# A change to a kernel

A Trainium2 kernel in Tile. Each change is traced through the code before it is run; then its result is given, and at the end why.

## The inputs

From the reference program:

~~~python
D_MODEL = 1024
BATCH = 1
SEQ = 256
DEPTH = 2
N_MIXERS = 3
DEEPNORM_ALPHA = (2.0 * DEPTH) ** 0.25
DEEPNORM_BETA = (8.0 * DEPTH) ** -0.25
LN_EPS = 1e-5
NEG_INF = -1e30
CONV_KERNEL = 31
SHORT_KERNEL = 3
NSA_HEADS = 16
NSA_KV_HEADS = 4
NSA_GROUP = NSA_HEADS // NSA_KV_HEADS
HEAD_DIM = D_MODEL // NSA_HEADS
CMP_BLOCK = 32
CMP_STRIDE = 16
SLC_BLOCK = 64
SLC_TOP_N = 16
SLC_FORCED_LOCAL = 2
FORCE_BONUS = 1e4
WINDOW = 512
PHI_HIDDEN = 2 * HEAD_DIM
NSA_QBLK = 64
NSA_IN_COLS = NSA_HEADS * HEAD_DIM + 6 * NSA_KV_HEADS * HEAD_DIM + 3 * NSA_HEADS
D_FF = 2816
N_EXPERTS = 8
TOP_K = 2
D_FF_EXPERT = 3584
kernel_name = "hybrid_conformer_shortconv_nsa_moe_deepnorm"
_drawn_inputs = setup_inputs
def setup_inputs(seed: int = 0) -> dict:
    key = jax.random.key(seed)
    ks = iter(jax.random.split(key, 40))
    f32 = jnp.float32
    D, dh = D_MODEL, HEAD_DIM
    nA, nB, nC = _count(N_MIXERS, 0), _count(N_MIXERS, 1), _count(N_MIXERS, 2)
    nDense, nMoE = _count(2, 0), _count(2, 1)
    def nrm(shape, scale):
        return jax.random.normal(next(ks), shape, f32) * scale
    def gain(shape):
        return 1.0 + nrm(shape, 0.02)
    beta = DEEPNORM_BETA
    return {
        "x": nrm((BATCH, SEQ, D), 1.0),
        "ln_mix_g": gain((DEPTH, D)),
        "ln_mix_b": nrm((DEPTH, D), 0.02),
        "ln_ffn_g": gain((DEPTH, D)),
        "ln_ffn_b": nrm((DEPTH, D), 0.02),
        "conf_w_in": nrm((nA, D, 2 * D), D ** -0.5),
        "conf_w_dw": nrm((nA, CONV_KERNEL, D), CONV_KERNEL ** -0.5),
        "conf_b_dw": nrm((nA, D), 0.02),
        "conf_ln_g": gain((nA, D)),
        "conf_ln_b": nrm((nA, D), 0.02),
        "conf_w_out": nrm((nA, D, D), beta * D ** -0.5),
        "sc_w_in": nrm((nB, D, 3 * D), D ** -0.5),
        "sc_w_conv": nrm((nB, SHORT_KERNEL, D), SHORT_KERNEL ** -0.5),
        "sc_w_out": nrm((nB, D, D), beta * D ** -0.5),
        "nsa_w_in": nrm((nC, D, NSA_IN_COLS), D ** -0.5),
        "nsa_pe_k": nrm((nC, CMP_BLOCK, dh), 0.1),
        "nsa_pe_v": nrm((nC, CMP_BLOCK, dh), 0.1),
        "nsa_wk1": nrm((nC, CMP_BLOCK * dh, PHI_HIDDEN), (CMP_BLOCK * dh) ** -0.5),
        "nsa_wk2": nrm((nC, PHI_HIDDEN, dh), PHI_HIDDEN ** -0.5),
        "nsa_wv1": nrm((nC, CMP_BLOCK * dh, PHI_HIDDEN), (CMP_BLOCK * dh) ** -0.5),
        "nsa_wv2": nrm((nC, PHI_HIDDEN, dh), PHI_HIDDEN ** -0.5),
        "nsa_w_out": nrm((nC, D, D), beta * D ** -0.5),
        "ffn_w_gate": nrm((nDense, D, D_FF), D ** -0.5),
        "ffn_w_up": nrm((nDense, D, D_FF), D ** -0.5),
        "ffn_w_down": nrm((nDense, D_FF, D), beta * D_FF ** -0.5),
        "moe_w_router": nrm((nMoE, D, N_EXPERTS), D ** -0.5),
        "moe_w_gate": nrm((nMoE, N_EXPERTS, D, D_FF_EXPERT), D ** -0.5),
        "moe_w_up": nrm((nMoE, N_EXPERTS, D, D_FF_EXPERT), D ** -0.5),
        "moe_w_down": nrm((nMoE, N_EXPERTS, D_FF_EXPERT, D), beta * D_FF_EXPERT ** -0.5),
    }
def setup_inputs(seed=0):
    import zlib
    import numpy as np
    out = dict(_drawn_inputs(seed))
    spreads = {}
    factors = {'conf_b_dw': 4.2, 'conf_ln_g': 8.0, 'conf_ln_b': 6.562}
    for name, (base, spread) in spreads.items():
        noise = np.random.default_rng([zlib.crc32(name.encode()), seed]).standard_normal(out[name].shape)
        drawn = base * np.exp(spread * noise) if base else spread * noise
        out[name] = __import__('jax').numpy.asarray(drawn.astype(out[name].dtype))
    for name, factor in factors.items():
        out[name] = (out[name] * factor).astype(out[name].dtype)
    return out
~~~

## The kernel

This version passes the check below. Parts that the changes do not touch are left out, as marked.

~~~python
import numpy as np
from contextlib import ExitStack
import concourse.bass as bass
import concourse.bacc as bacc
import concourse.tile as tile
from concourse import bass_utils, mybir
from concourse.bass import ds
from concourse.masks import make_identity
F32 = mybir.dt.float32
F32R = mybir.dt.float32r
I32 = mybir.dt.int32
AF = mybir.ActivationFunctionType
ALU = mybir.AluOpType
AX = mybir.AxisListType
PSUM = bass.MemoryType.PSUM
P = 128
D = 1024
KD = D // P
T = 256
NB = T // P
DEPTH = 2
ALPHA = (2.0 * DEPTH) ** 0.25
EPS = 1e-5
CK = 31
SK = 3
DFF = 2816
NF = DFF // P
NE = 8
DFE = 3584
NCH = DFE // 512
CAP = 128
FAR = 1.0e6
BIG = 3.0e38
NVEC = CK + 3 + SK
RAW = 5
RAW2 = 2
LENT = {2: 0, 12: 2}
HALF = CAP // 2
ROWS = 17
AHEAD = 4
RING = ((0, 4), (1, 4))
TURN = (0, 1) * 4
HL = 8
N_PE = [6, 6, 7, 7, 7, 7, 7, 11]
N_POOL = [3, 3, 3, 3, 3, 3, 3, 0]
PE_TAPS = [list(range(2, 2 + n)) for n in N_PE]
POOL_TAPS = [list(range(CK - n, CK)) for n in N_POOL]
DG = 15
HELD = 2
HOOK = 3
EARLY = (4, 5, 6)
FREED = {0: 1, 1: 1, 6: 1}
JOIN = 4
SPLIT = 3
RW = [[2, 4], [0, 6], 3, 2]
ZW = [10, 2]
PRE0 = 4
N_WARM = [9, 3, 3]
class Stream:
    def __init__(self, nc, hlp, fill, total, then):
        self.nc, self.hlp, self.fill, self.total, self.then = nc, hlp, fill, total, then
        self.raw, self.hl = {}, {}
        self.nload = self.nprep = self.nfree = 0
        self.sub = nc.vector
    def load(self, src, n=1):
        for _ in range(n):
            if self.nload == self.total:
                self.then.load(src)
                continue
            t = src()
            for s in [slice(0, 1024), slice(1024, 2048)] if self.nload == 0 else [slice(0, 2048)]:
                self.fill(self.nload, t[:, s], s)
            self.raw[self.nload] = (t, src)
            self.nload += 1
    def done(self, n=1):
        self.nfree += n
        self.prep(self.nfree + HL)
    def prep(self, upto, parts=1):
        nc = self.nc
        while self.nprep < min(upto, 2 * self.total):
            i, c = divmod(self.nprep, 2)
            t, src = self.raw[i]
            g = TURN[self.nprep % HL]
            w = self.hlp.tile([P, 2, 1024], F32R, tag="w%d" % g, name="w", bufs=dict(RING)[g])
            self.hl[self.nprep] = w
            self.hl.pop(self.nprep - HL, None)
            n = 1024 // parts
            for m in range(parts):
                d, s = slice(m * n, (m + 1) * n), slice(c * 1024 + m * n, c * 1024 + (m + 1) * n)
                nc.scalar.copy(w[:, 0, d], t[:, s])
                self.sub.tensor_sub(w[:, 1, d], t[:, s], w[:, 0, d].bitcast(F32))
            self.nprep += 1
            if c == 1:
                del self.raw[i]
                self.load(src)
    def w(self, i, c0, n):
        w = self.hl[2 * i + c0 // 1024]
        s = slice(c0 % 1024, c0 % 1024 + n)
        return w[:, 0, s], w[:, 1, s]
class Tiles:
    def __init__(self, nc, hlp, fill, total):
        self.nc, self.hlp, self.fill, self.total = nc, hlp, fill, total
        self.raw, self.hl, self.dropped = {}, {}, []
        self.nload = self.nprep = self.nfree = 0
        self.sub = nc.vector
    def load(self, src, n=1):
        for _ in range(n):
            if self.nload < self.total:
                t, i = src(), self.nload
                for s in self.pieces(i):
                    self.fill(i, t[:, s], s)
                self.raw[i] = (t, src)
                self.nload += 1
    def pieces(self, i):
        if i == self.total - 1:
            return [slice(c * 1024 + m * 512, c * 1024 + (m + 1) * 512) for m in range(2) for c in range(2)]
        return [slice(0, 1024), slice(1024, 2048)] if i == 0 else [slice(0, 2048)]
    def part(self, s):
        i = self.nprep // 2
        if i not in self.hl:
            self.hl[i] = [self.hlp.tile([P, 2048], F32R, tag="w%d" % g, name=n, bufs=b)
                          for (g, b), n in zip(RING, ("wh", "wl"))]
        t, (h, l) = self.raw[i][0], self.hl[i]
        self.nc.scalar.copy(h[:, s], t[:, s])
        self.sub.tensor_sub(l[:, s], t[:, s], h[:, s].bitcast(F32))
        if s.stop == 2048:
            src = self.raw.pop(i)[1]
            if src not in self.dropped:
                self.load(src)
    def prep_half(self):
        c = self.nprep % 2
        self.part(slice(c * 1024, (c + 1) * 1024))
        self.nprep += 1
    def prep(self, upto):
        while self.nprep < 2 * min(upto, self.total):
            if self.nprep % 2:
                self.prep_half()
            elif self.nprep == 2 * self.total - 2:
                for s in self.pieces(self.total - 1):
                    self.part(s)
                self.nprep += 2
            else:
                self.part(slice(0, 2048))
                self.nprep += 2
    def done(self):
        self.hl.pop(self.nfree)
        self.nfree += 1
        self.prep(self.nfree + AHEAD)
    def w(self, i, c0, n):
        s = slice(c0, c0 + n)
        return self.hl[i][0][:, s], self.hl[i][1][:, s]
def build(nc, tc, a, out):
    with ExitStack() as ctx:
        pool = lambda n, b=1, **k: ctx.enter_context(tc.tile_pool(name=n, bufs=b, **k))
        rawp, hlp = pool("raw", RAW), pool("hl")
        cp, sp, xp, keep = pool("const"), pool("small", 4), pool("x", 1), pool("keep")
        ps = {}
        def banks(c, **n):
            for k, v in n.items():
                ps[k] = c.enter_context(tc.tile_pool(name="ps" + k, bufs=v, space=PSUM))
        ctx.enter_context(tc.manual_schedule())
        def bankA():
            return ps["A"].tile([P, 512], F32, tag="A", name="A")
        def bankB():
            return ps["B"].tile([P, 512], F32, tag="B", name="B")
        def bankT():
            return ps["T"].tile([P, 512], F32, tag="T", name="T")
# ... lines 168 to 190 left out
        def fill(i, t, s):
            nc.sync.dma_start(t, a[order[i][0]][order[i][1]][:, s])
        def moe_fill(i, t, s):
            k, e, c, hf = moe_order[i]
            nc.sync.dma_start(t, a[k][e, c, hf][:, s])
        def blocks(i):
            t = xp.tile([P, NB, D], F32, tag="x%d" % i, name="x")
            return [t[:, b, :] for b in range(NB)]
        x = blocks(0)
        ones = cp.tile([P, P], F32, name="ones")
        nc.vector.memset(ones, 1.0)
        mhalf = cp.tile([P, 1], F32, name="mhalf")
# ... lines 203 to 207 left out
        ring = lambda p, t="raw": lambda: p.tile([P, 2048], F32, tag=t, name="raw")
        ms = Tiles(nc, hlp, moe_fill, len(moe_order))
        st = Stream(nc, hlp, fill, len(order), ms)
        st.load(ring(rawp))
        mr = cp.tile([P, 2, D], F32, tag="misc", name="misc")
# ... lines 213 to 221 left out
        ident = cp.tile([P, P], F32, name="ident")
        make_identity(nc, ident)
        rev = cp.tile([P, NE], F32, name="rev")
        nc.gpsimd.iota(rev, pattern=[[-1, NE]], base=NE, channel_multiplier=0,
                       allow_small_or_imprecise_dtypes=True)
        iota = cp.tile([P, CAP], F32, name="iota")
# ... lines 228 to 233 left out
        def next_lnv(rows=False):
            i = len(lnv)
            gb = cp.tile([P, 2, D], F32, tag="ln", name="ln")
            g, bb = gb[:, 0, :], gb[:, 1, :]
            for t, j in ((g, 2 * i), (bb, 2 * i + 1)):
                v = a["lnv"][j:j + 1, :]
                if rows:
                    nc.sync.dma_start(t[0:1, :], v)
                else:
                    nc.sync.dma_start(t, v.partition_broadcast(P).rearrange("p a d -> p (a d)"))
            lnv.append((g, bb))
        def spread(t, h):
            pt = bankT()
            nc.tensor.matmul(pt, ones[0:1, :], t[0:1, h], start=True, stop=True)
            nc.scalar.copy(t[:, h], pt)
        def acc3(out, lhs, rhs, first, last):
            nc.tensor.matmul(out, lhs[0], rhs[0], start=first, stop=False)
            nc.tensor.matmul(out, lhs[0], rhs[1], start=False, stop=False)
            nc.tensor.matmul(out, lhs[1], rhs[0], start=False, stop=last)
        def table(func):
            nc.scalar.activation(mhalf, mhalf, func)
            nc.gpsimd.memset(mhalf, -0.5)
        def warm(bk, n):
            for _ in range(n):
                nc.tensor.matmul(bk[:, 0:P], ones, ones, start=True, stop=True)
        def split(dst_h, dst_l, src):
            nc.scalar.copy(dst_h, src)
            nc.vector.tensor_sub(dst_l, src, dst_h.bitcast(F32))
        def cut(xt, k, b=None):
            s = slice(0, T) if b is None else slice(b * P, (b + 1) * P)
            return xt[0][:, k, s], xt[1][:, k, s]
        halves = [slice(0, 512), slice(512, 1024)]
        def moments(s):
            mv = sp.tile([P, 2], F32, tag="mv", name="mv")
            nc.vector.bn_aggr(mv, s)
            ve = sp.tile([P, 1], F32, tag="ve", name="ve")
            nc.vector.tensor_scalar(ve, mv[:, 1:2], EPS, None, op0=ALU.add)
            rs = sp.tile([P, 1], F32, tag="rs", name="rs")
            nc.gpsimd.tensor_tensor(rs, ve, mhalf, op=ALU.pow)
            return mv[:, 0:1], rs
        def new_stats(n):
            return sp.tile([P, n, 6], F32, tag="bn%d" % n, name="bn")
        def layer_norm(r, s, dst, i):
            mu, rs = moments(s)
            g, bb = lnv[i]
            for h in halves:
                nc.vector.scalar_tensor_tensor(r[:, h], r[:, h], mu, g[:, h], op0=ALU.subtract, op1=ALU.mult)
                nc.vector.scalar_tensor_tensor(dst[:, h], r[:, h], rs, bb[:, h], op0=ALU.mult, op1=ALU.add)
        def ln_tiles():
            return rows_r, new_stats(2)
        def ln_half(xb, bk, h, r, s):
            nc.vector.scalar_tensor_tensor(r[:, halves[h]], xb[:, halves[h]], ALPHA, bk[h],
                                           op0=ALU.mult, op1=ALU.add)
            nc.vector.bn_stats(s[:, h, :], r[:, halves[h]])
        after = {}
        def ln_finish(r, s, i, b):
            if b == 0:
                after[i] = blocks((i + 1) % 2)
            layer_norm(r, s, after[i][b], i)
            return after[i][b]
        def post_ln(xb, bk, i, b):
            r, s = ln_tiles()
            for h in range(2):
                ln_half(xb, bk, h, r, s)
            return ln_finish(r, s, i, b)
        def transpose_half(src, k0, bank=bankT):
            pt = bank()
            for j in range(4):
                nc.tensor.transpose(pt[:, j * P:(j + 1) * P], src[:, (k0 + j) * P:(k0 + j + 1) * P], ident)
            return pt.rearrange("p (k t) -> p k t", k=4)
        def transpose_split(src, b, xt, bank=bankT, ks=(0, 4)):
            for k0 in ks:
                pt = transpose_half(src, k0, bank)
                s = (slice(None), slice(k0, k0 + 4), slice(b * P, (b + 1) * P))
                split(xt[0][s], xt[1][s], pt)
        def new_xt(p):
            return tuple(p.tile([P, KD, T], F32R, tag=t, name=t, bufs=1) for t in ("xth", "xtl"))
        def rows_mm(i, kk, lhs, bk, first, last):
            for h in range(2):
                acc3(bk[h], lhs, st.w(i, kk * D + h * 512, 512), first, last)
        def project(base, xt, xs, i, mid, early, last, part=None):
            eager = part is not None
            ys = [None, None]
# ... lines 317 to 353 left out
        def lead(base, n, pool, xt):
            tm = {}
            def block(b, bank, post=None, hook=lambda: None):
                for t in range(n):
                    bk = bank()[:, 0:2 * P]
                    for k in range(KD):
                        acc3(bk, cut(xt, k, b), st.w(base + t, k * 2 * P, 2 * P), k == 0, k == KD - 1)
                        if k == HOOK and t == n - 1:
                            hook()
                        if b == NB - 1 and k == KD // 2 - 1:
                            st.done()
                    tm[t, b] = pool.tile([P, 2 * P], F32, tag="tm", name="tm", bufs=2 * n)
                    nc.scalar.copy(tm[t, b], bk)
                    if b == NB - 1 and t >= 1:
                        post(t - 1)
                    if b == NB - 1:
                        st.done()
                if b == NB - 1:
                    post(n - 1)
            def place(t, i, dst):
                for b in range(NB):
                    nc.tensor.transpose(dst[:, b * P:(b + 1) * P], tm[t, b][:, i * P:(i + 1) * P], ident)
            return block, place
        def small(n, shape, dt=F32):
            return cp.tile(shape, dt, tag=n, name=n)
        def pair(n, shape):
            return [small(n + str(b), shape) for b in range(NB)]
# ... lines 381 to 383 left out
        def scope(name, **nb):
            c = ExitStack()
            p = c.enter_context(tc.tile_pool(name=name, bufs=2))
            banks(c, **nb)
            return c, p
# ... lines 389 to 398 left out
        upad = ap.tile([P, KD, T + CK - 1], F32, name="upad", bufs=1)
        nc.gpsimd.memset(upad[:, :, 0:CK - 1], 0.0)
        ctok = [rows_r, xp.tile([P, D], F32, tag="x1", name="ctok")]
        def conv_diag(f):
            dgs = []
            for j in PE_TAPS[f]:
                dg = ap.tile([P, P], F32, tag="dg", name="dg", bufs=DG)
                nc.scalar.mul(dg, ident, vec[:, f, j:j + 1])
                dgs.append(dg)
            return dgs
        def conv_taps(f, dgs):
            pt = bankT()
            for n, (j, dg) in enumerate(zip(PE_TAPS[f], dgs)):
                for b in range(NB):
                    nc.tensor.matmul(pt[:, b * P:(b + 1) * P], upad[:, f, j + b * P:j + (b + 1) * P], dg,
                                     start=(n == 0 and b == 0), stop=False)
            return pt
        def conv_dve(f):
            pa = [bankB()[:, 0:T] for m in range(2)]
            acc = [ap.tile([P, T], F32, tag="acc%d" % m, name="acc") for m in range(2)]
            prods = [ap.tile([P, T], F32, tag="pr", name="pr") if n else prod for n in range(len(POOL_TAPS[f]))]
# ... lines 420 to 423 left out
            def run(lo, hi):
                for n in range(lo, hi):
                    j = js[n]
                    dst = acc[n % 2] if n >= len(js) - 2 else pa[n % 2]
                    nc.vector.scalar_tensor_tensor(dst, upad[:, f, j:j + T], vec[:, f, j:j + 1], pa[n % 2],
                                                   op0=ALU.mult, op1=ALU.add)
            cut = len(js) - HELD if f < n_ci - 1 else len(js)
            def extra():
                for n, j in enumerate(POOL_TAPS[f]):
                    nc.scalar.mul(prods[n], upad[:, f, j:j + T], vec[:, f, j:j + 1])
                    if n:
                        nc.gpsimd.tensor_add(prods[0], prods[0], prods[n])
            def finish():
                run(cut, len(js))
                m = (len(js) - 2) % 2
                for pr in prods[0:1]:
                    nc.gpsimd.tensor_add(acc[m], acc[m], pr)
            run(0, cut)
            return acc, finish, extra
        def conv_tail(f, pt, acc):
            for m in range(2):
                for b in range(NB):
                    nc.tensor.matmul(pt[:, b * P:(b + 1) * P], acc[m][:, b * P:(b + 1) * P], ident,
                                     start=False, stop=(m == 1 and b == NB - 1))
            for b in range(NB):
                nc.scalar.copy(ctok[b][:, f * P:(f + 1) * P], pt[:, b * P:(b + 1) * P])
        def conv_stats(f, *bl):
            for b in bl:
                nc.vector.bn_stats(cst[b][:, f, :], ctok[b][:, f * P:(f + 1) * P])
        accs, pts, dgs = {}, {}, {}
        held = lambda: None
        for f in range(n_ci + 2):
            if f < n_ci:
# ... lines 457 to 475 left out
                sg = dp.tile([P, T], F32, tag="sg", name="sg")
# ... lines 477 to 494 left out
        st.sub = nc.vector
        base += n_ci
        zt = new_xt(ap)
        mom = {}
        def normed(b, k0, n):
            c = ctok[b][:, k0 * P:(k0 + n) * P]
            mu, rs = mom[b]
            nc.vector.tensor_scalar(c, c, mu, rs, op0=ALU.subtract, op1=ALU.mult)
        def activated(b, k0, n):
            pt = bankT()
            for j in range(n):
                nc.tensor.transpose(pt[:, j * P:(j + 1) * P], ctok[b][:, (k0 + j) * P:(k0 + j + 1) * P], ident)
            sl = ap.tile([P, 4, P], F32, tag="sl", name="sl")
            for j in range(n):
                k = k0 + j
                nc.scalar.activation(sl[:, j, :], pt[:, j * P:(j + 1) * P], AF.Silu,
                                     bias=vec[:, k, CK + 2:CK + 3], scale=vec[:, k, CK + 1:CK + 2])
            s = (slice(None), slice(k0, k0 + n), slice(b * P, (b + 1) * P))
            nc.vector.tensor_copy(zt[0][s], sl[:, 0:n, :])
            nc.vector.tensor_sub(zt[1][s], sl[:, 0:n, :], zt[0][s].bitcast(F32))
# ... lines 515 to 526 left out
        def z_part(b, k):
            if b == 0 and k == 0:
                activated(0, 4, 4)
                normed(1, 4, 4)
            if b == 0 and k == 1:
                st.done(0)
            if b == 0 and k == 3:
                activated(1, 0, 4)
            if b == 0 and k == 5:
                activated(1, 4, 4)
        xt = new_xt(keep)
        hs = {}
        def hidden(f, pm):
            sg = dp.tile([P, T], F32, tag="sg", name="sg")
            nc.scalar.activation(sg, pm[:, 0:T], AF.Silu)
            hf = dp.tile([P, T], F32, tag="hf", name="hf")
            nc.vector.tensor_mul(hf, sg, pm[:, T:2 * T])
            hh = fp.tile([P, T], F32R, tag="hh", name="hh", bufs=7)
            hl = fp.tile([P, T], F32R, tag="hl", name="hl", bufs=7)
            split(hh, hl, hf)
            hs[f] = (hh, hl)
        def post(t):
            pm = bankB()
            for g in range(2):
                place(t, g, pm[:, g * T:(g + 1) * T])
            hidden(t, pm)
        block, place = lead(base + n_co, n_lead, dp, xt)
        x1 = project(base, zt, x, 0, lambda b, y: transpose_split(y, b, xt), lambda y: None,
                     lambda hook: block(0, bankB, hook=hook), z_part)
        next_lnv()
        ac.close()
# ... lines 558 to 560 left out
        dn = [[bankA(), bankA()] for b in range(NB)]
        def down(f, i, bl, hook=lambda k: None):
            for kk in range(2):
                hook(4 * kk)
                k = 2 * f + kk
                for b in bl:
                    bs = slice(b * P, (b + 1) * P)
                    rows_mm(base + i, kk, [h[:, bs] for h in hs[k]], dn[b], k == 0, k == NF - 1)
                if bl[-1] == 1 and k < NF - 2:
                    if len(bl) == 2 or k < NF - 4:
                        st.done()
                    else:
                        st.nfree += 1
        for i, (kind, f) in enumerate(ffn_order[:-n_last]):
            if i < n_lead:
                continue
            if kind == "ffn_gu":
# ... lines 578 to 585 left out
                st.done()
            else:
                down(f, i, [0, 1])
        nl = len(ffn_order)
        x2 = [None, None]
        xt = new_xt(keep)
        for b in range(NB):
            for m in range(n_last, 0, -1):
                down(NF // 2 - m, nl - m, [b],
                     (lambda k: transpose_split(x2[0], 0, xt, ks=(k,))) if b == 1 and m == 1 else lambda k: None)
            if b == 1:
                st.prep(st.nprep + 1)
            x2[b] = post_ln(x1[b], dn[b], 1, b)
            if b == 1:
                st.done(0)
        base += nl
        next_lnv()
        fc.close()
        dc.close()
        mk = pool("marks")
        fold = mk.tile([P, P], F32, name="fold")
        nc.gpsimd.memset(fold[:, HALF:P], 0.0)
        nc.gpsimd.tensor_add(fold[:, 0:HALF], ident[:, 0::2], ident[:, 1::2])
        rawq = pool("raw2", RAW2)
        st.load(ring(rawq), RAW2)
        sc, scp = scope("short", A=4, B=2, T=2)
        block, place = lead(base, n_lead, scp, xt)
        block(0, bankB, hook=lambda: transpose_split(x2[1], 1, xt))
        st.done(2)
        chp = scp.tile([P, 2, T + SK - 1], F32, name="chp", bufs=1)
        nc.gpsimd.memset(chp[:, :, 0:SK - 1], 0.0)
        yt = new_xt(scp)
        def conv_gate(f, dsts):
            cs = scp.tile([P, T], F32, tag="sg", name="sg")
            nc.scalar.copy(cs, dsts[0])
            ch = chp[:, f % 2, :]
            nc.vector.tensor_mul(ch[:, SK - 1:], cs, dsts[1])
            yc = scp.tile([P, T], F32, tag="hf", name="hf")
            nc.vector.tensor_scalar(yc, ch[:, 0:T], vec[:, f, CK + 3:CK + 4], None, op0=ALU.mult)
            for j in range(1, SK):
                nc.vector.scalar_tensor_tensor(yc, ch[:, j:j + T], vec[:, f, CK + 3 + j:CK + 4 + j], yc,
                                               op0=ALU.mult, op1=ALU.add)
            nc.vector.tensor_mul(yc, yc, dsts[2])
            split(yt[0][:, f, :], yt[1][:, f, :], yc)
        sd = {}
        def dst(m):
            f, i = m // 3, m % 3
            if i == 0:
                pc, pb = bankA(), bankA()
                sd[f] = [pc[:, 0:T], pc[:, T:2 * T], pb[:, 0:T]]
            return sd[f][i]
        def finish(m):
            if m % 3 == 2:
                conv_gate(m // 3, sd.pop(m // 3))
        def post(t):
            for i in range(2):
                place(t, i, dst(2 * t + i))
                finish(2 * t + i)
        block(1, bankB, post)
        for t in range(n_lead, n_sc):
            ds_ = [dst(2 * t), dst(2 * t + 1)]
            shared = (2 * t) % 3 == 0
            for k in range(KD):
                for j in range(2):
                    acc3(ds_[j], st.w(base + t, k * 2 * P + j * P, P), cut(xt, k),
                         k == 0 and not (shared and j == 1), k == KD - 1 and not (shared and j == 0))
                if k == KD // 2 - 1 and t < n_sc - 2:
                    st.done()
            finish(2 * t)
            finish(2 * t + 1)
            if t < n_sc - 2:
                st.done()
# ... lines 658 to 661 left out
        def route_x(b, y):
            if b == 0:
                xfs["w"] = bankA()
            xf = [scp.tile([P, 2, P], F32, tag="tm", name="xf", bufs=2 * n_lead) for _ in range(KD // 2)]
            for k0 in (0, 4):
                pt = transpose_half(y, k0, bankA)
                for m in range(2):
                    nc.scalar.copy(xf[k0 // 2 + m], pt[:, 2 * m:2 * m + 2, :])
                warm(xfs["w"], RW[b][0])
            L = bankB()[:, 0:NE]
            for k in range(KD):
                nc.tensor.matmul(L, xf[k // 2][:, k % 2, :], wr[:, k, :], start=(k == 0), stop=(k == KD - 1))
            xfs[b] = L
            warm(xfs["w"], RW[b][1])
        def route_d(b):
            L = xfs[b]
# ... lines 678 to 691 left out
        def count(b):
            nc.tensor.matmul(pp[:, b * NE:(b + 1) * NE], tri, sel[:, b, :], start=(b == 0), stop=False)
            for j in range(b + 1, 3):
                nc.tensor.matmul(pp[:, j * NE:(j + 1) * NE], ones, sel[:, b, :], start=False,
                                 stop=(b == 1 and j == 2))
        xk = new_xt(keep)
        x3h, x3l = ([t.rearrange("p k t -> p (k t)")[:, b * D:(b + 1) * D] for b in range(NB)] for t in xk)
        def split3(b, y):
            nc.scalar.copy(x3h[b], y)
            nc.vector.tensor_sub(x3l[b], y, x3h[b].bitcast(F32))
        lent = [ring(xp, "x0"), lambda: mr.rearrange("p a d -> p (a d)"), ring(cp, "ln")]
        def borrow(hook):
            hook()
            route_d(0)
            count(0)
            route_d(1)
            warm(xfs["w"], RW[2])
            count(1)
            warm(xfs["w"], RW[3])
            for src in lent:
                ms.load(src)
        x3 = project(base, yt, x2, 2, route_x, lambda y: split3(0, y), borrow)
        nc.vector.tensor_add(posm, posm, pp[:, 0:2 * NE].rearrange("p (b e) -> p b e", b=NB))
        base += n_co
        sc.close()
        banks(ctx, A=2, B=4, T=2)
        mp = pool("moe")
        def rows_of(es):
            io = mp.tile([P, 4 * CAP], F32, tag="sg", name="io")
            back = io[:, 2 * CAP:3 * CAP]
            nc.gpsimd.iota(back, pattern=[[1, HALF], [0, 2]], base=0, channel_multiplier=0,
                           allow_small_or_imprecise_dtypes=True)
            nc.gpsimd.tensor_sub(back, back, iota)
            for i, e in enumerate(es):
                nc.vector.scalar_tensor_tensor(io[:, i * CAP:(i + 1) * CAP], back, few[:, e:e + 1], iota,
                                               op0=ALU.mult, op1=ALU.add)
            return [io[:, i * CAP:(i + 1) * CAP] for i in range(len(es))]
        def one_hot(cols, ios=(iota, iota)):
            oh = [mp.tile([P, 2 * CAP], F32R, tag="oh%d" % b, name="oh") for b in range(NB)]
            for i, c in enumerate(cols):
                for b in range(NB):
                    nc.vector.tensor_scalar(oh[b][:, i * CAP:(i + 1) * CAP], ios[i], c[b], None, op0=ALU.is_equal)
            return oh
        def gather(oh, i):
            xe = mp.tile([P, KD, CAP, 2], F32R, tag="xe", name="xe", bufs=2)
            def part(k0, hl):
                pt = bankT()
                for j in range(4):
                    for b in range(NB):
                        nc.tensor.matmul(pt[:, j * P:(j + 1) * P], (x3h, x3l)[hl][b][:, (k0 + j) * P:(k0 + j + 1) * P],
                                         oh[b][:, i * CAP:(i + 1) * CAP], start=(b == 0), stop=(b == NB - 1))
                pv = pt.rearrange("p (k c) -> p k c", c=CAP)
                dst = xe[:, k0:k0 + 4, :, hl]
                nc.scalar.copy(dst, pv)
            return xe, [lambda k0=k0, hl=hl: part(k0, hl) for k0 in (0, 4) for hl in range(2)]
        def turn_hot(oh, n):
            oht = mp.tile([P, 2, NB, P], F32R, tag="oht", name="oht")
            def trans():
                pt = bankT()[:, 0:n * NB * P]
                for i in range(n):
                    for b in range(NB):
                        m = i * NB + b
                        nc.tensor.transpose(pt[:, m * P:(m + 1) * P], oh[b][:, i * CAP:(i + 1) * CAP].bitcast(F32),
                                            ident)
                nc.scalar.copy(oht[:, 0:n, :, :], pt.rearrange("p (i b t) -> p i b t", i=n, b=NB))
            return [oht[:, i, :, :] for i in range(n)], trans
        def either(sel, packed, plain):
            if sel is None:
                plain()
            else:
                with tc.If(sel > 0) as c:
                    packed()
                with c.Else():
                    plain()
        def products(sel, todo):
            def packed():
                for out, x, (h, l), first, last in todo:
                    v = x[:, 0:HALF, :].rearrange("p c t -> p (c t)")
                    nc.tensor.matmul(out, v, h, start=first, stop=False)
                    nc.tensor.matmul(out, v, l, start=False, stop=last)
            def plain():
                for out, x, w, first, last in todo:
                    acc3(out, (x[:, :, 0], x[:, :, 1]), w, first, last)
            either(sel, packed, plain)
        def up_tile(sel, bk, xe, s, i, hf):
            products(sel, [(bk, xe[:, k], s.w(i, (k % 4) * 512, 512), k == 0, k == KD - 1)
                           for k in range(4 * hf, 4 * hf + 4)])
        def down_tile(sel, py, ht, c, s, i, t, hs=(0, 1)):
            products(sel, [(py[h], ht[:, 2 * t + kk], s.w(i, kk * D + h * 512, 512),
                            c == 0 and t == 0 and kk == 0, c == NCH - 1 and t == 1 and kk == 1)
                           for kk in range(2) for h in hs])
        def leave(bk, tag):
            t = mp.tile([P, 512], F32, tag=tag, name=tag, bufs=2 if tag == "gs" else 1)
            nc.scalar.copy(t, bk)
            return t
        def hidden_a(sel, gs, us):
            pg, pu = bankT(), bankT()
            def turn(packed):
                for p, t in ((pg, gs), (pu, us)):
                    for j in range(4):
                        js = slice(j * P, (j + 1) * P)
                        if packed:
                            nc.tensor.matmul(p[:, js], t[:, js], fold, start=True, stop=True)
                        else:
                            nc.tensor.transpose(p[:, js], t[:, js], ident)
            either(sel, lambda: turn(True), lambda: turn(False))
            sg = mp.tile([P, 512], F32, tag="sg", name="sg")
            nc.scalar.activation(sg, pg, AF.Silu)
            nc.vector.tensor_mul(sg, sg, pu)
            return sg
        def hidden_b(hid):
            ht = mp.tile([P, 1024], F32R, tag="ht", name="ht", bufs=2)
            ht = ht.rearrange("p (j c t) -> p j c t", c=CAP, t=2)
            hv = hid.rearrange("p (j c) -> p j c", c=CAP)
            nc.scalar.copy(ht[:, :, :, 0], hv)
            nc.vector.tensor_sub(ht[:, :, :, 1], hv, ht[:, :, :, 0].bitcast(F32))
            return ht
        ys = []
        def evacuate(py, h):
            split(ys[0][:, halves[h]], ys[1][:, halves[h]], py[h])
        def scatter(oht, gcols, h):
            def part(b):
                s = halves[h]
                pt = bankT()
                nc.tensor.matmul(pt, oht[:, b, :], ys[0][:, s], start=True, stop=False)
                nc.tensor.matmul(pt, oht[:, b, :], ys[1][:, s], start=False, stop=True)
                nc.vector.scalar_tensor_tensor(oacc[b][:, s], pt, gcols[b], oacc[b][:, s],
                                               op0=ALU.mult, op1=ALU.add)
            return [lambda b=b: part(b) for b in range(NB)]
        pcols = lambda e: [posm[:, b, e:e + 1] for b in range(NB)]
        gcols = lambda e: [gate[:, b, e:e + 1] for b in range(NB)]
        xes, ohts, todo = {}, {}, []
        over, few, fewi = small("over", [P, NE]), small("few", [P, NE]), small("fewi", [P, NE], I32)
        nc.vector.tensor_scalar(few, pp[:, 2 * NE:3 * NE], float(HALF), None, op0=ALU.is_le)
        oh = one_hot([pcols(0), pcols(1)])
        nc.vector.tensor_copy(fewi, few)
        nc.vector.tensor_scalar(over, pp[:, 2 * NE:3 * NE], float(CAP), None, op0=ALU.is_gt)
        split3(1, x3[1])
        ms.prep(AHEAD)
        xes[0], parts = gather(oh, 0)
        for p in parts:
            p()
        xes[1], gb0 = gather(oh, 1)
        oacc = x3
        nov, novi = small("nov", [P, 1]), small("novi", [P, 1], I32)
        def gates():
            nc.scalar.activation(e2, e2, AF.Exp)
            for b in range(NB):
                g1, g2, t1 = small("g1", [P, 1]), small("g2", [P, 1]), small("t1", [P, NE])
                nc.vector.tensor_scalar(g1, e2[:, b:b + 1], 1.0, None, op0=ALU.add)
                nc.vector.reciprocal(g1, g1)
                nc.vector.tensor_mul(g2, e2[:, b:b + 1], g1)
                nc.vector.tensor_scalar(t1, o1[b], g1, None, op0=ALU.mult)
                nc.vector.scalar_tensor_tensor(gate[:, b, :], o2[b], g2, t1, op0=ALU.mult, op1=ALU.add)
            nc.vector.reduce_sum(nov, over, axis=AX.X)
            nc.vector.tensor_copy(novi, nov)
        todo += [lambda b=b: nc.scalar.mul(oacc[b], x3[b], ALPHA) for b in range(NB)] + [gates]
        def one():
            if todo:
                todo.pop(0)()
        rb = [[None, None] for b in range(NB)]
        def begin(b, h, bank):
            rb[b][h] = bank()
            nc.tensor.matmul(rb[b][h], ident, oacc[b][:, halves[h]], start=True, stop=False)
        gsl = small("gsl", [P, 2])
        def slot_gates():
            pt = bankT()[:, 0:2]
            for j in range(2):
                for b in range(NB):
                    nc.tensor.matmul(pt[:, j:j + 1], oh[b][:, j * CAP:(j + 1) * CAP].bitcast(F32),
                                     gate[:, b, NE - 2 + j:NE - 1 + j], start=(b == 0), stop=(b == NB - 1))
            nc.scalar.copy(gsl, pt)
        sels, pys, hids, hts, accs, left = ({} for _ in range(6))
        def finish(e):
            py = pys.pop(e)
            if not ys:
                ys.extend(t.bitcast(F32R) for t in blocks(0))
            assert not todo
            for h in range(2):
                evacuate(py, h)
            for h in range(2):
                todo.extend(scatter(ohts.pop(e) if h else ohts[e], gcols(e), h))
        def turn(e, c):
            hids[e, c] = hidden_a(sels[e], *left.pop((e, c)))
        def keep_h(e, c):
            hts[e, c] = hidden_b(hids.pop((e, c)))
        def settle(y, e, py, h):
            s, g = halves[h], gsl[:, e % 2:e % 2 + 1]
            nc.scalar.mul(y[0][:, s], py[h], g)
            nc.vector.scalar_tensor_tensor(y[1][:, s], py[h], g, y[0][:, s].bitcast(F32),
                                           op0=ALU.mult, op1=ALU.subtract)
        def land(y, e, h):
            s = halves[h]
            for n in range(2):
                for b in range(NB):
                    nc.tensor.matmul(rb[b][h], ohts[e][:, b, :], y[n][:, s], start=False,
                                     stop=(e == NE - 1 and n == 1))
        gat, yb = gb0, []
        def slot(i):
            k, e, c, hf = moe_order[i]
            if k == "md":
                if c == 0 and hf == 0:
                    pys[e] = [bankB(), bankB()]
                if c == NCH - 1 and hf == 1 and e >= NE - 2:
                    for h in range(2):
                        down_tile(sels[e], pys[e], hts[e, c], c, ms, i, 1, (h,))
                        settle(ys if e % 2 == 0 else yb, e, pys[e], h)
                else:
                    down_tile(sels[e], pys[e], hts[e, c], c, ms, i, hf)
            else:
                if k == "mg" and c == 0 and hf == 0:
                    sels[e] = nc.tensor.value_load(fewi[0:1, e:e + 1], min_val=0, max_val=1)
                if hf == 0:
                    accs[e] = bankA()
                up_tile(sels[e], accs[e], xes[e], ms, i, hf)
            ms.done()
            if k != "md" and hf == 1:
                left.setdefault((e, c), []).append(leave(accs.pop(e), "gs" if k == "mg" else "us"))
            if k == "md" and hf == 1 and c == NCH - 1 and e < NE - 2:
                finish(e)
        def fetch(n):
            for _ in range(n):
                if gat:
                    gat.pop(0)()
        i = 0
        for q in range(NQ):
            p, c = divmod(q, NCH)
            ea, eb = 2 * p, 2 * p + 1
            more = ea + 2 < NE
            if q in LENT:
                ms.dropped.append(lent[LENT[q]])
            if q == ROWS:
                todo.append(lambda: next_lnv(True))
            if q == ROWS + 1:
                todo += [lambda t=t, h=h: spread(t, h) for t in lnv[3] for h in halves]
            if c == 2:
                (ohts[ea], ohts[eb]), trans = turn_hot(oh, 2)
                todo.append(trans)
                if not more:
                    todo.append(slot_gates)
            pb = divmod(q - 1, NCH)
            for n in range(12):
                kind = (("mg", "mu", "md"), ("md", "mg", "mu"))[n % 2][n // 4]
                if moe_order[i][0] == kind and moe_order[i][1] % 2 == n % 2:
                    slot(i)
                    i += 1
                if n == 3 and q:
                    turn(2 * pb[0] + 1, pb[1])
                if n == 4 and q:
                    keep_h(2 * pb[0] + 1, pb[1])
                if n == 9:
                    turn(ea, c)
                if n == 10:
                    keep_h(ea, c)
                if c == 0 and n in (0, 1, 2):
                    fetch(2 if n == 0 else 1)
                if c == NCH - 1 and more:
                    if n == 6:
                        xes[ea + 2], gat = gather(oh, 0)
                    if n in (6, 7, 8, 10):
                        fetch(1)
                    if n == 11:
                        xes[eb + 2], gat = gather(oh, 1)
                if n == 11 and c == 1:
                    oh = one_hot([pcols(ea), pcols(eb)], rows_of((ea, eb)))
                if n == 11 and c == NCH - 2 and more:
                    oh = one_hot([pcols(ea + 2), pcols(eb + 2)])
                if n in (0, 1, 2, 5, 6, 7, 11):
                    one()
        assert not todo and not gat
        yt2 = rawq.tile([P, 2, D], F32R, tag="raw", name="yb")
        yb.extend([yt2[:, 0, :], yt2[:, 1, :]])
        slot(i)
        begin(0, 0, bankA)
        begin(0, 1, bankA)
        slot(i + 1)
        turn(NE - 1, NCH - 1)
        slot(i + 2)
        keep_h(NE - 1, NCH - 1)
        begin(1, 0, bankT)
        begin(1, 1, bankT)
        slot(i + 3)
        slot(i + 4)
# ... lines 975 to 977 left out
        for h in range(2):
            land(yb, NE - 1, h)
        def final(src):
            g, bb = lnv[3]
            stats = [new_stats(2) for b in range(NB)]
            fin = [[mp.tile([P, 512], F32, tag=t, name="fin", bufs=n) for t, n in tags]
# ... lines 984 to 992 left out
            for h in range(2):
                nc.scalar.mul(fin[0][h], fin[0][h], mr[0][1])
                nc.gpsimd.tensor_add(fin[0][h], fin[0][h], bb[:, halves[h]])
                nc.vector.scalar_tensor_tensor(fin[1][h], fin[1][h], mr[1][1], bb[:, halves[h]],
                                               op0=ALU.mult, op1=ALU.add)
# ... lines 998 to 1000 left out
        for b in range(NB):
            for h in range(2):
                nc.scalar.copy(oacc[b][:, halves[h]], rb[b][h])
        n = nc.values_load(novi[0:1, 0:1], min_val=0, max_val=3,
                           skip_runtime_bounds_check_because="two of 256 tokens' choices fill at most 3 experts past 128")
        with tc.For_i(0, n, 1):
# ... lines 1007 to 1014 left out
            for b in range(NB):
# ... lines 1016 to 1018 left out
                nc.vector.reduce_sum(gx[:, b:b + 1], tt, axis=AX.X)
            nc.vector.tensor_scalar(px, px, -float(CAP), None, op0=ALU.add)
            er = nc.sync.value_load(ei[0:1, 0:1], min_val=0, max_val=NE - 1)
            torder = []
            for c in range(NCH):
                torder += [("mg", c, 0), ("mg", c, 1), ("mu", c, 0), ("mu", c, 1), ("md", c, 0), ("md", c, 1)]
            def tfill(i, t, s):
                k, c, hf = torder[i]
                nc.sync.dma_start(t, a[k][ds(er, 1), c, hf].rearrange("a p c -> p (a c)")[:, s])
            ts = Tiles(nc, hlp, tfill, len(torder))
            ts.load(ring(rawp), RAW)
            ts.prep(AHEAD)
            oh = one_hot([[px[:, b:b + 1] for b in range(NB)]])
            xe, parts = gather(oh, 0)
            (oht,), trans = turn_hot(oh, 1)
            for p in parts + [trans]:
                p()
            py = [bankB(), bankB()]
            for c in range(NCH):
                banks_, left = [bankA(), bankA()], []
                for m in range(4):
                    up_tile(None, banks_[m // 2], xe, ts, 6 * c + m, m % 2)
                    if m % 2:
                        left.append(leave(banks_[m // 2], ("gs", "us")[m // 2]))
                    ts.done()
                ht = hidden_b(hidden_a(None, *left))
                for m in range(2):
                    down_tile(None, py, ht, c, ts, 6 * c + 4 + m, m)
                    ts.done()
            for h in range(2):
                evacuate(py, h)
                for p in scatter(oht, [gx[:, b:b + 1] for b in range(NB)], h):
                    p()
            final([[oacc[b][:, h] for h in halves] for b in range(NB)])
def layout(i):
    f = lambda k: np.asarray(i[k])
    arr = {}
    arr["x"] = f("x").reshape(T, D)
    arr["conf_in"] = f("conf_w_in")[0].reshape(KD, P, 2, KD, P)[:, :, ::-1].transpose(3, 1, 2, 0, 4).reshape(KD, P, 2048)
    rows = lambda w: w.reshape(-1, 2, P, D).transpose(0, 2, 1, 3).reshape(-1, P, 2048)
    arr["conf_out"] = rows(f("conf_w_out")[0])
    gu = np.stack([f("ffn_w_gate")[0], f("ffn_w_up")[0]])
# ... lines 1061 to 1064 left out
    arr["sc_out"] = rows(f("sc_w_out")[0])
    cols = lambda w: w.reshape(NE, 2, 4, P, NCH, 512).transpose(0, 4, 1, 3, 2, 5).reshape(NE, NCH, 2, P, 2048)
    arr["mg"] = cols(f("moe_w_gate")[0])
    arr["mu"] = cols(f("moe_w_up")[0])
    arr["md"] = (f("moe_w_down")[0].reshape(NE, NCH, 2, 2, P, D).transpose(0, 1, 2, 4, 3, 5)
                 .reshape(NE, NCH, 2, P, 2048))
    vec = np.concatenate([f("conf_w_dw")[0], f("conf_b_dw"), f("conf_ln_g"), f("conf_ln_b"), f("sc_w_conv")[0]])
    arr["vec"] = vec.reshape(NVEC, KD, P).transpose(2, 1, 0)
# ... lines 1073 to 1076 left out
def kernel(**inputs):
    arr = layout(inputs)
    nc = bacc.Bacc("TRN2", target_bir_lowering=False, num_devices=1)
    a = {k: nc.dram_tensor(k, v.shape, F32, kind="ExternalInput").ap() for k, v in arr.items()}
    o = nc.dram_tensor("out_0_dram", (T, D), F32, kind="ExternalOutput").ap()
    with tile.TileContext(nc) as tc:
        build(nc, tc, a, o)
    if not nc.is_finalized():
        nc.finalize()
    r = bass_utils.run_bass_kernel_spmd(nc, [arr], core_ids=[0])
    return np.asarray(r.results[0]["out_0_dram"]).reshape(1, T, D)
~~~

## The check

Each version is built for the chip and then run in the instruction-level simulator with its race detector on. The run must end, and the outputs must be finite and agree with the reference within bounds. A version can fail by a data race, a semaphore race, a deadlock, NaN or inf, wrong values, a read of memory that it has not written, or a refusal by the build. The simulator fills memory that was never written with NaN and refuses most reads of bytes that still belong to an earlier tile. Tile gives a tile its slot at its first write; tiles of one tag take their slots in the order in which the code first writes them, while other ready work may be reordered; a deadlock over slots is found when the kernel is built. The race detector takes semaphore waits and drains, with what follows from them, as order. Queue order serves between TensorE's matmuls and transposes, except in the row-tile case below; on another engine it does not order a compute instruction's write after an earlier compute instruction's read, whatever the distance. It also counts as data races, when nothing orders them, two engines on one PSUM bank and 32-partition quadrant, reads included; two matmuls from different row tiles of one tiling mode into one bank and quadrant; and two Pool instructions in which different Q7 cores both read or both write the same 16 partitions, the cores being counted from each operand's start partition. A wait on an engine's compute instruction covers its earlier compute instructions. Most reads of SBUF or PSUM bytes last written under another tensor's name are refused, padding included.

## Change 1, to the kernel above

~~~diff
--- before.py
+++ after.py
@@ -33,10 +33,10 @@
 BIG = 3.0e38
 NVEC = CK + 3 + SK
 RAW = 5
-RAW2 = 2
-LENT = {2: 0, 12: 2}
+LENT = {2: 0, 24: 2}
 HALF = CAP // 2
-ROWS = 17
+ROWS = 25
+SPOTS = (0, 1, 4, 5, 7, 8)
 AHEAD = 4
 RING = ((0, 4), (1, 4))
 TURN = (0, 1) * 4
@@ -603,11 +603,8 @@
         fc.close()
         dc.close()
         mk = pool("marks")
-        fold = mk.tile([P, P], F32, name="fold")
-        nc.gpsimd.memset(fold[:, HALF:P], 0.0)
-        nc.gpsimd.tensor_add(fold[:, 0:HALF], ident[:, 0::2], ident[:, 1::2])
-        rawq = pool("raw2", RAW2)
-        st.load(ring(rawq), RAW2)
+        fold = mk.tile([P, HALF], F32, name="fold")
+        nc.gpsimd.tensor_add(fold, ident[:, 0::2], ident[:, 1::2])
         sc, scp = scope("short", A=4, B=2, T=2)
         block, place = lead(base, n_lead, scp, xt)
         block(0, bankB, hook=lambda: transpose_split(x2[1], 1, xt))
@@ -732,18 +729,25 @@
                 for b in range(NB):
                     nc.vector.tensor_scalar(oh[b][:, i * CAP:(i + 1) * CAP], ios[i], c[b], None, op0=ALU.is_equal)
             return oh
-        def gather(oh, i):
-            xe = mp.tile([P, KD, CAP, 2], F32R, tag="xe", name="xe", bufs=2)
+        def tokens():
+            xe = mp.tile([P, KD * 2, CAP, 2], F32R, tag="xe", name="xe", bufs=2)
+            xv = xe.rearrange("p (k i) c t -> p k i c t", i=2)
+            return xe, [xv[:, :, i] for i in range(2)]
+        def gather(oh, xe, i=None):
+            n, w, c0 = (2, 2 * CAP, 0) if i is None else (4, CAP, i * CAP)
             def part(k0, hl):
                 pt = bankT()
-                for j in range(4):
+                for j in range(n):
                     for b in range(NB):
-                        nc.tensor.matmul(pt[:, j * P:(j + 1) * P], (x3h, x3l)[hl][b][:, (k0 + j) * P:(k0 + j + 1) * P],
-                                         oh[b][:, i * CAP:(i + 1) * CAP], start=(b == 0), stop=(b == NB - 1))
-                pv = pt.rearrange("p (k c) -> p k c", c=CAP)
-                dst = xe[:, k0:k0 + 4, :, hl]
-                nc.scalar.copy(dst, pv)
-            return xe, [lambda k0=k0, hl=hl: part(k0, hl) for k0 in (0, 4) for hl in range(2)]
+                        nc.tensor.matmul(pt[:, j * w:(j + 1) * w], (x3h, x3l)[hl][b][:, (k0 + j) * P:(k0 + j + 1) * P],
+                                         oh[b][:, c0:c0 + w], start=(b == 0), stop=(b == NB - 1))
+                if i is None:
+                    dst = xe[:, 2 * k0:2 * k0 + 4, :, hl]
+                else:
+                    dst = xe.rearrange("p (k i) c t -> p k i c t", i=2)[:, k0:k0 + n, i, :, hl]
+                nc.scalar.copy(dst, pt.rearrange("p (k c) -> p k c", c=CAP))
+            return [lambda k0=k0 + d, hl=hl: part(k0, hl)
+                    for k0 in (0, 4) for hl in range(2) for d in range(0, 4, n)]
         def turn_hot(oh, n):
             oht = mp.tile([P, 2, NB, P], F32R, tag="oht", name="oht")
             def trans():
@@ -791,7 +795,7 @@
                     for j in range(4):
                         js = slice(j * P, (j + 1) * P)
                         if packed:
-                            nc.tensor.matmul(p[:, js], t[:, js], fold, start=True, stop=True)
+                            nc.tensor.matmul(p[:, j * P:j * P + HALF], t[:, js], fold, start=True, stop=True)
                         else:
                             nc.tensor.transpose(p[:, js], t[:, js], ident)
             either(sel, lambda: turn(True), lambda: turn(False))
@@ -828,10 +832,9 @@
         nc.vector.tensor_scalar(over, pp[:, 2 * NE:3 * NE], float(CAP), None, op0=ALU.is_gt)
         split3(1, x3[1])
         ms.prep(AHEAD)
-        xes[0], parts = gather(oh, 0)
-        for p in parts:
+        xe, (xes[0], xes[1]) = tokens()
+        for p in gather(oh, xe, 0):
             p()
-        xes[1], gb0 = gather(oh, 1)
         oacc = x3
         nov, novi = small("nov", [P, 1]), small("novi", [P, 1], I32)
         def gates():
@@ -886,7 +889,7 @@
                 for b in range(NB):
                     nc.tensor.matmul(rb[b][h], ohts[e][:, b, :], y[n][:, s], start=False,
                                      stop=(e == NE - 1 and n == 1))
-        gat, yb = gb0, []
+        gat, yb = gather(oh, xe, 1), []
         def slot(i):
             k, e, c, hf = moe_order[i]
             if k == "md":
@@ -907,8 +910,6 @@
             ms.done()
             if k != "md" and hf == 1:
                 left.setdefault((e, c), []).append(leave(accs.pop(e), "gs" if k == "mg" else "us"))
-            if k == "md" and hf == 1 and c == NCH - 1 and e < NE - 2:
-                finish(e)
         def fetch(n):
             for _ in range(n):
                 if gat:
@@ -924,11 +925,6 @@
                 todo.append(lambda: next_lnv(True))
             if q == ROWS + 1:
                 todo += [lambda t=t, h=h: spread(t, h) for t in lnv[3] for h in halves]
-            if c == 2:
-                (ohts[ea], ohts[eb]), trans = turn_hot(oh, 2)
-                todo.append(trans)
-                if not more:
-                    todo.append(slot_gates)
             pb = divmod(q - 1, NCH)
             for n in range(12):
                 kind = (("mg", "mu", "md"), ("md", "mg", "mu"))[n % 2][n // 4]
@@ -943,23 +939,28 @@
                     turn(ea, c)
                 if n == 10:
                     keep_h(ea, c)
-                if c == 0 and n in (0, 1, 2):
-                    fetch(2 if n == 0 else 1)
-                if c == NCH - 1 and more:
-                    if n == 6:
-                        xes[ea + 2], gat = gather(oh, 0)
-                    if n in (6, 7, 8, 10):
-                        fetch(1)
-                    if n == 11:
-                        xes[eb + 2], gat = gather(oh, 1)
-                if n == 11 and c == 1:
+                if q == 0 and n in (0, 2):
+                    fetch(2)
+                if c == 1 and n == 6:
                     oh = one_hot([pcols(ea), pcols(eb)], rows_of((ea, eb)))
-                if n == 11 and c == NCH - 2 and more:
+                if c == 2 and n == 4:
+                    (ohts[ea], ohts[eb]), trans = turn_hot(oh, 2)
+                    todo.append(trans)
+                    if not more:
+                        todo.append(slot_gates)
+                if c == 3 and n == 6 and more:
                     oh = one_hot([pcols(ea + 2), pcols(eb + 2)])
-                if n in (0, 1, 2, 5, 6, 7, 11):
+                if c == 4 and n == 0 and more:
+                    xe, (xes[ea + 2], xes[eb + 2]) = tokens()
+                    gat = gather(oh, xe)
+                if 4 <= c and n in (0, 6, 11):
+                    fetch(1)
+                if n in SPOTS or (c == 1 and n == 11):
                     one()
+                if q >= NCH and (c, n) in ((0, 10), (1, 5)):
+                    finish(ea - 2 + c)
         assert not todo and not gat
-        yt2 = rawq.tile([P, 2, D], F32R, tag="raw", name="yb")
+        yt2 = rawp.tile([P, 2, D], F32R, tag="raw", name="yb")
         yb.extend([yt2[:, 0, :], yt2[:, 1, :]])
         slot(i)
         begin(0, 0, bankA)
@@ -1029,7 +1030,8 @@
             ts.load(ring(rawp), RAW)
             ts.prep(AHEAD)
             oh = one_hot([[px[:, b:b + 1] for b in range(NB)]])
-            xe, parts = gather(oh, 0)
+            xe, (xe0, _) = tokens()
+            parts = gather(oh, xe, 0)
             (oht,), trans = turn_hot(oh, 1)
             for p in parts + [trans]:
                 p()
@@ -1037,7 +1039,7 @@
             for c in range(NCH):
                 banks_, left = [bankA(), bankA()], []
                 for m in range(4):
-                    up_tile(None, banks_[m // 2], xe, ts, 6 * c + m, m % 2)
+                    up_tile(None, banks_[m // 2], xe0, ts, 6 * c + m, m % 2)
                     if m % 2:
                         left.append(leave(banks_[m // 2], ("gs", "us")[m // 2]))
                     ts.done()
~~~

### Trace

1. The hunks, in order.
- Constants: `RAW2` goes; `LENT` drops the "ln" ring at q=24 instead of 12; `ROWS` 17→25; new `SPOTS`.
- `fold` shrinks to [P, HALF]; its memset, pool `raw2` and `st.load(ring(rawq), RAW2)` go.
- `tokens()`: one "xe" tile [P, 16, 128, 2] F32R, bufs=2, for two experts. `gather` gains a pair mode, 256 columns per matmul in a bankT.
- `hidden_a`: the packed matmul writes 64 of each 128 columns of `pg`/`pu`.
- First gathers use `tokens()`.
- `finish(e)` leaves `slot`.
- Main loop: new places for `one_hot`, `turn_hot`, `gather`, `fetch`, `one`, `finish`.
- `yt2` comes from `rawp`, tag "raw".
- The overflow loop uses `tokens()` and `xe0`.

2. Space. "xe" per slot: 16·128·2·4 = 16384 B, two slots 32768 B, formerly 16384 B: +16384. `raw2` was 2·2048·4 = 16384 B: −16384. `fold` 512→256 B. Net −256 B, so the total does not grow.

3. Gather shapes. Pair mode: n=2, w=256, j=0,1 fills `pt[:, 0:512]`, one bank. `oh[b][:, 0:256]` holds expert i at columns i·128. The bank reads (j, i, c); `dst = xe[:, 2*k0:2*k0+4, :, hl]` has index 2k+i, matching `"(k i)"`. Parts k0 = 0,2,4,6 × hl = 8 parts cover all 16 rows. j=1's `start` clears the bank's bits after j=0's group has ended; only bits are cleared, so the data of j=0 stays. Single mode: n=4, `range(0,4,4)` gives 4 parts into `[:, k0:k0+4, i, :, hl]`. Correct indices.

4. Fetch counts. `gat = gather(oh, xe, 1)` has 4 parts; q=0, n=0 and n=2 fetch 2 each. Expert eb's "mg" kind is `("md","mg","mu")[n // 4]`, odd n=5,7, so `xes[1]` is complete first. For later pairs `gat` is set at c=4, n=0 before `fetch(1)`; c=4,5,6 × n=0,6,11 = 9 fetches for 8 parts. The list is empty by c=6, n=6, before q=7 reads `xes[2]`. Two live "xe" tiles, bufs=2; the tile of pair p+2 follows the last read of pair p.

5. "oh" order. Tag "oh0"/"oh1" has one slot. q=0: readers end at n=2; c=1 n=6 writes the `rows_of` version; c=2 n=4 `turn_hot` binds it and `trans` is popped in the same n (4 is in SPOTS); c=3 n=6 writes the next pair's; c=4 gathers from it until c=6. `rows_of` uses tag "sg": `hids` of eb is consumed by `keep_h` at n=4, `turn(ea)` comes at n=9, so n=6 finds the slot free.

6. `todo` and `finish`. q=0 holds 3 items, popped at n=0,1,4. At q=7: `finish(0)` at n=10; ea's last "md" slots ran at q=6, n=8,10. It asserts `not todo` (true) and adds 4 scatters. `pys[2]` is opened at q=7... `md` for ea, c=0 lies at even n=8, so `pys[2] = [bankB(), bankB()]` is written at n=8 while `pys[0]` and `pys[1]` are both unevacuated. Is the B pool (4 banks) exceeded? That depends on `moe_order`, which is left out. The tail after the loop runs five or more extra `slot` calls with only one `turn(NE - 1, ...)`, and the placement of `finish` at (0,10) suggests a lag there, but the lines do not settle it. A later-written evacuation on ScalarE is a slot wait that the build resolves or reports; no verdict rests on it.

7. Continuing the count. q=8: `one()` at n=0,1,4,5 pops the 4 scatters, then `finish(1)` at n=5 passes its assert; 4 more are popped at n=7,8,11 and q=9 n=0. `trans` at q=9 n=4 rewrites the single "oht" slot after the last scatter that reads `ohts[1]`. `ys` is rewritten by `finish(1)` after its scatters were traced. q=23: `trans` n=4, `slot_gates` n=5. q=25: `next_lnv(True)` n=0; q=26: four spreads n=0,1,4,5. `todo` is empty at the end.

8. "ln" ring. Dropped at q=24; a q has 12 slots, and the raw ring holds at most 5+3 tiles, so its last tile is prepared within q=24, before the DMA at q=25 takes tag "ln". `yt2` in "raw": all loads are consumed by the last `prep`, and its first write is `settle` on the final slot; `yb` is read by `land` before the `For_i` ring reuses the 5 slots.

9. Packed `turn`. `fold[q, c] = 1` for q = 2c, 2c+1, so `p[:, j*P : j*P+64]` holds hi+lo sums. Columns j·128+64..j·128+127 were written as zeros by the old 128-wide `fold`; now neither matmul touches them. `start=True` clears bits only, as the Trainium skill page "PSUM — Partial Sum Buffer" states; the old data stays. The next lines read the whole banks: `nc.scalar.activation(sg, pg, AF.Silu)` and `nc.vector.tensor_mul(sg, sg, pu)`, 512 columns each. `pg`, `pu` are fresh `bankT()` tiles of a 2-slot tag, whose previous writers were earlier "T" tiles (gather `pt`, earlier `pg`/`pu`). In the packed branch the activation therefore reads 256 columns per partition last written for an earlier tile.

10. Is the packed branch taken? `sels[e]` loads `fewi`, `few = count <= 64`. 256 tokens × 2 choices = 512 over 8 experts, mean 64. The counts sum to 512, so at least one expert has at most 64. The packed branch runs for at least one expert on any input, 7 chunks each.

11. Would the values matter if the read were allowed? `hidden_b` copies all 128 columns to `ht`, but packed `products` uses `x[:, 0:HALF, :]` only, so stale columns are dropped. The arithmetic is sound; the question is purely the read. The check refuses most reads of bytes that still belong to an earlier tile, padding included. Every T tile carries the name "T", which leaves some room: a check by name alone would let this through. The rule as stated for tiles is stricter, and the first packed `turn` reads columns 64..127 that this `pg` never received.

12. Weighing. Space, shapes, fetch and `todo` counts close. The B-bank question in step 6 rests on unseen `moe_order` and stays a lesser build-time possibility. The certain event on every schedule is the full-bank Silu read of `pg` after a half-written packed turn, met at the first expert with at most 64 tokens. The forecast is a refusal of that read as another tile's data; a pass remains possible if the equal name hides it.

Verdict before the run: it reads memory that it has not written, or goes out of bounds (chance of passing: 27 in 100).

### Result

The version read memory that it had not written, or went out of bounds.

~~~text
RuntimeError: Attempt to read data for psum tensor T_4900 (id: 134) accessed memory that's potentially conflicting with
  - T_4711 (line 167, 
~~~

## Trying a fix

Steps 9 and 11 found it: T_4900 fits `pg` or `pu`, T_4711 the earlier owner, made at line 167 in `bankT`; the message is cut there. All 128 columns per block need writing; the Silu stands outside the TensorE-only branch, so the wide zero-padded `fold` returns.

~~~diff
--- before.py
+++ after.py
@@ -604,6 +604,7 @@
         dc.close()
         mk = pool("marks")
-        fold = mk.tile([P, HALF], F32, name="fold")
-        nc.gpsimd.tensor_add(fold, ident[:, 0::2], ident[:, 1::2])
+        fold = mk.tile([P, P], F32, name="fold")
+        nc.gpsimd.memset(fold[:, HALF:P], 0.0)
+        nc.gpsimd.tensor_add(fold[:, 0:HALF], ident[:, 0::2], ident[:, 1::2])
         sc, scp = scope("short", A=4, B=2, T=2)
         block, place = lead(base, n_lead, scp, xt)
@@ -796,5 +797,5 @@
                         js = slice(j * P, (j + 1) * P)
                         if packed:
-                            nc.tensor.matmul(p[:, j * P:j * P + HALF], t[:, js], fold, start=True, stop=True)
+                            nc.tensor.matmul(p[:, js], t[:, js], fold, start=True, stop=True)
                         else:
                             nc.tensor.transpose(p[:, js], t[:, js], ident)
~~~

Both branches now write all 512 columns of `pg` and `pu` before the Silu and product read them. `fold` grows by 256 bytes, making step 2's net change zero. Step 6's bank doubt looks weak: `keep_h(ea, c)` follows the slot at n=10, so that slot likely handles chunk c-1, and `finish(1)` precedes the next pair's banks. A later fault, hidden by this early stop, remains the main risk. Chance of passing: 80 in 100.

The patched version passed the check.

The run confirms that writing the full blocks of `pg` and `pu` ends the refusal and that nothing it hid fails this check; the patched version was not run on a chip. The patch cures the fault at its source and gives up the narrow `fold` with its 256 bytes and the half-width packed matmul. The overflow loop passes `None` for `sel`, takes the plain branch and needs no mending.

## Why change 1 failed

The deciding rule is the check's: most reads of bytes last written under another tensor are refused, whether or not the values are used later. Before the change the zero columns of `fold` protected the whole-bank reads, since each packed matmul also wrote the upper half of its block. Only the checker objects here: by the Trainium skill page "PSUM — Partial Sum Buffer" unwritten bytes stay readable.

The trace in hindsight. Steps 9 and 10 decided it. Step 6 is false where it puts ea's last "md" slots at q=6 and opens `pys[2]` at q=7, n=8: `keep_h(ea, c)` sets `hts[ea, c]` at n=10, after that n's `slot(i)`, so ea's "md" of chunk c cannot run before the next q. The doubt in steps 11 and 12, that the shared name "T" might hide the read, is settled: the message lists two separate tensors. The B-bank question of step 6 was left open although the printed lines settle it: `pys[2]` opens no earlier than q=8, n=8, after `finish(0)` at q=7, n=10 and `finish(1)` at q=8, n=5, so four B banks suffice there; the patched version keeps the same `finish` placement and the same B pool. Step 8's twelve slots per q rested on the left-out `moe_order`, and as a general count it is false: q=0 and q=1 run fewer, since no "md" slot can run before its `hts` entry is set. Step 8 needs the count only for q=24.

To carry over. When a write into a rotating tile is narrowed, compare the bytes written in each branch with the full extent of every later read of that tile; most reads that reach bytes still belonging to an earlier tile are refused even where the extra values are dropped afterwards.
